# A change to a kernel

A Trainium2 kernel in raw Bass. Each change is traced through the code before it is run; then its result is given, and at the end why.

## The inputs

From the reference program:

~~~python
D_MODEL = 1024
BATCH = 1
SEQ = 256
DEPTH = 2
GRID_W = 64
A_HEADS = 4
A_DH = 64
B_HEADS = 8
B_DH = 64
NA_MAX_ROWS = 8
NA_COLS = 16
T5_BUCKETS = 32
T5_MAX_DIST = 128
Q_BLOCK = 128
C_HEADS = 4
C_DK = 128
C_DV = 256
C_GATE_RANK = 16
C_GATE_NORM = 16.0
C_CHUNK = 64
N_GROUPS = 4
EXP_PER_GROUP = 8
N_EXPERTS = N_GROUPS * EXP_PER_GROUP
TOP_K_IN_GROUP = 2
D_EXPERT = 512
EPS = 1e-6
MIX_WIDTH = A_HEADS * 2 * A_DH + B_HEADS * B_DH
EV_IN = 3 * A_HEADS * 2 * A_DH + 3 * B_HEADS * B_DH
OD_SIZES = (C_HEADS * C_DK, C_HEADS * C_DK, C_HEADS * C_DV, C_HEADS * C_DV, C_GATE_RANK, C_GATE_RANK)
OD_IN = sum(OD_SIZES)
N_EVEN = (DEPTH + 1) // 2
N_ODD = DEPTH // 2
kernel_name = "hybrid_diffattn_natten_gla_hmoe"
_drawn_inputs = setup_inputs
def setup_inputs(seed: int = 0) -> dict:
    key = jax.random.key(seed)
    ks = jax.random.split(key, 26)
    nrm = lambda k, shape, scale: jax.random.normal(k, shape, jnp.float32) * scale
    gain = lambda k, shape: 1.0 + nrm(k, shape, 0.02)
    return {
        'x': nrm(ks[0], (BATCH, SEQ, D_MODEL), 1.0),
        't5_bias': nrm(ks[1], (T5_BUCKETS, A_HEADS), 0.5),
        'norm_mix': gain(ks[2], (DEPTH, D_MODEL)),
        'norm_ffn': gain(ks[3], (DEPTH, D_MODEL)),
        'norm_final': gain(ks[4], (D_MODEL,)),
        'ev_w_in': nrm(ks[5], (N_EVEN, D_MODEL, EV_IN), D_MODEL ** -0.5),
        'ev_lambda': nrm(ks[6], (N_EVEN, 4, A_DH), 0.1),
        'ev_subln': gain(ks[7], (N_EVEN, 2 * A_DH)),
        'ev_rpb': nrm(ks[8], (N_EVEN, B_HEADS, 2 * NA_MAX_ROWS - 1, 2 * NA_COLS - 1), 0.5),
        'ev_w_out': nrm(ks[9], (N_EVEN, MIX_WIDTH, D_MODEL), MIX_WIDTH ** -0.5),
        'od_w_in': nrm(ks[10], (N_ODD, D_MODEL, OD_IN), D_MODEL ** -0.5),
        'od_w_gk_fwd': nrm(ks[11], (N_ODD, C_GATE_RANK, C_HEADS * C_DK), C_GATE_RANK ** -0.5),
        'od_b_gk_fwd': nrm(ks[12], (N_ODD, C_HEADS * C_DK), 0.1),
        'od_w_gk_bwd': nrm(ks[13], (N_ODD, C_GATE_RANK, C_HEADS * C_DK), C_GATE_RANK ** -0.5),
        'od_b_gk_bwd': nrm(ks[14], (N_ODD, C_HEADS * C_DK), 0.1),
        'od_out_norm': gain(ks[15], (N_ODD, C_DV)),
        'od_w_out': nrm(ks[16], (N_ODD, C_HEADS * C_DV, D_MODEL), (C_HEADS * C_DV) ** -0.5),
        'moe_w_grp': nrm(ks[17], (DEPTH, D_MODEL, N_GROUPS), D_MODEL ** -0.5),
        'moe_b_grp': nrm(ks[18], (DEPTH, N_GROUPS), 0.01),
        'moe_w_exp': nrm(ks[19], (DEPTH, D_MODEL, N_EXPERTS), D_MODEL ** -0.5),
        'moe_b_exp': nrm(ks[20], (DEPTH, N_EXPERTS), 0.01),
        'moe_w_gate': nrm(ks[21], (DEPTH, N_EXPERTS, D_MODEL, D_EXPERT), D_MODEL ** -0.5),
        'moe_w_up': nrm(ks[22], (DEPTH, N_EXPERTS, D_MODEL, D_EXPERT), D_MODEL ** -0.5),
        'moe_w_down': nrm(ks[23], (DEPTH, N_EXPERTS, D_EXPERT, D_MODEL), D_EXPERT ** -0.5),
    }
def setup_inputs(seed=0):
    import zlib
    import numpy as np
    out = dict(_drawn_inputs(seed))
    spreads = {}
    factors = {'norm_final': 2.869, 'od_b_gk_fwd': 2.71, 'od_out_norm': 3.193, 'moe_b_exp': 3.342}
    for name, (base, spread) in spreads.items():
        noise = np.random.default_rng([zlib.crc32(name.encode()), seed]).standard_normal(out[name].shape)
        drawn = base * np.exp(spread * noise) if base else spread * noise
        out[name] = __import__('jax').numpy.asarray(drawn.astype(out[name].dtype))
    for name, factor in factors.items():
        out[name] = (out[name] * factor).astype(out[name].dtype)
    return out
~~~

## The kernel

This version passes the check below. Parts that the changes do not touch are left out, as marked.

~~~python
from contextlib import ExitStack
import math
import concourse.bass as bass
import numpy as np
from concourse import mybir
OUTS = ["out"]
P = 128
F32 = mybir.dt.float32
I32 = mybir.dt.int32
ALU = mybir.AluOpType
ACT = mybir.ActivationFunctionType
AX_X = mybir.AxisListType.X
SEQ, D = 256, 1024
TILES = SEQ // P
KT = D // P
EPS = 1e-6
HALF = 512
# ... lines 18 to 21 left out
ROWS = SEQ // GRID_W
# ... lines 23 to 25 left out
C_HEADS, C_DK, C_DV, C_RANK, C_CHUNK = 4, 128, 256, 16, 64
# ... lines 27 to 31 left out
FT = D_EXPERT // P
QUARTER = D // 4
LAST_PARTS = ((0, 2), (2, 3), (3, 4))
KINDS = ("gate", "up", "down")
LIGHT, LIGHT_SLOTS = 3, 32
HEAVY, HEAVY_SLOTS = 2, 64
ROUND_SLOTS = LIGHT * LIGHT_SLOTS
# ... lines 39 to 41 left out
LIGHT_GROUPS = LIGHT_EXPERTS // GROUP
EARLY_GROUPS = LIGHT_GROUPS - 1
HEAVY_ROUND = 2 * EARLY_GROUPS
ROUNDS = HEAVY_ROUND + 3
LAST = ROUNDS - 1
MOE_GROUPS = LIGHT_GROUPS + 1
MAX_EXTRA = SEQ // LIGHT_SLOTS - 1
UNIT = 8 * HALF
IN_UNITS = 6
# ... lines 51 to 85 left out
def distance_rows(t5_bias):
    rel = np.arange(2 * SEQ) - (SEQ - 1)
    half, exact = T5_BUCKETS // 2, T5_BUCKETS // 4
# ... lines 89 to 93 left out
    at = P - 1 + np.arange(3 * P)[None, :] - np.arange(P)[:, None]
# ... lines 95 to 101 left out
        for rows, blocks in ((slice(0, EDGE_Q), (2 * t, 2 * t + 1)), (slice(EDGE_Q, P), (2, 1))):
# ... lines 103 to 128 left out
    for m, at in enumerate((0, 32)):
# ... lines 130 to 135 left out
def build(nc, A, out):
    ctx = ExitStack()
    with ctx:
        def sb(name, shape, dt=F32):
            return ctx.enter_context(nc.sbuf_tensor("sb_" + name, shape, dt))
        def sem(name):
            return ctx.enter_context(nc.semaphore(name))
        ctx.enter_context(nc.allow_non_contiguous_dma(reason="small strided constants"))
        x = sb("x", [P, TILES, D])
        hn = sb("hn", [P, TILES, D])
# ... lines 146 to 151 left out
        psum = ctx.enter_context(nc.psum_tensor("psum", [P, 8, HALF], F32))
        unit = [weights[:, u * UNIT:(u + 1) * UNIT] for u in range(IN_UNITS + 3)]
        SLOT = {"gate": 0, "up": 3, "down": 6}
        arena = weights[:, IN_UNITS * UNIT:]
        held = arena[:, 3 * UNIT:4 * UNIT]
        held_down = arena[:, 4 * UNIT:5 * UNIT]
        used = [0]
        def carve(n):
            used[0] += n
            assert used[0] <= ARENA, used[0]
            return arena[:, used[0] - n:used[0]]
        ident = cst[:, C_IDENT:C_IDENT + 128]
        tri = [cst[:, C_TRIF:C_TRIF + 128], cst[:, C_TRIB:C_TRIB + 128]]
        before = cst[:, C_RANKU:C_RANKU + 128]
# ... lines 166 to 178 left out
        gain = params[:, 0:4 * KT].rearrange("p (n j) -> p n j", n=4)
# ... lines 180 to 190 left out
        used[0] = 0
# ... lines 192 to 212 left out
        used[0] = 0
# ... lines 214 to 217 left out
        lg = carve(4 * HALF).rearrange("p (c n) -> p c n", c=4)
        GATE_ROW = 32
# ... lines 220 to 223 left out
        assert used[0] >= 3 * UNIT
        wgk = carve(HALF)
        wgf = carve(KT * (GATE_ROW + C_RANK)).rearrange("p (j c) -> p j c", j=KT)
        assert used[0] <= 4 * UNIT
        inv_row.append(carve(SEQ))
        att = carve(HALF)
        attm = carve(3 * SEQ).rearrange("p (b n) -> p b n", b=3)
        ktok = carve(2 * HALF).rearrange("p (b t m n) -> p b t m n", b=2, t=2, m=2)
        state = carve(2 * 2 * 3 * C_DV).rearrange("p (b m c n) -> p b m c n", b=2, m=2, c=3)
        o1 = hn
        lastg = tiny(2 * C_HEADS * 4).rearrange("p (m h c) -> p m h c", m=2, h=C_HEADS)
# ... lines 235 to 243 stand in the diff
        rt_b = carve(TILES * 32).rearrange("p (t c) -> p t c", t=TILES)
        rt_oh = carve(TILES * 4).rearrange("p (t c) -> p t c", t=TILES)
        rt_sel = carve(TILES * 8).rearrange("p (t c) -> p t c", t=TILES)
        rt_o1 = carve(TILES * 8).rearrange("p (t c) -> p t c", t=TILES)
        rt_o2 = carve(TILES * 8).rearrange("p (t c) -> p t c", t=TILES)
# ... lines 249 to 258 left out
        rt_from = carve(3 * LIGHT_EXPERTS).rearrange("p (k e) -> p k e", k=3)
        rt_c = carve(20)
        gfin = held[:, 0:D]
        y = hn
        in_full = [sem(f"in_full{c}") for c in range(IN_UNITS)]
        out_full = sem("out_full")
# ... lines 265 to 270 stand in the diff
        third_psum, third_done, third_scat, third_added = (
            sem("third_psum"), sem("third_done"), sem("third_scat"), sem("third_added"))
        x_loaded = [sem(f"x_loaded{t}") for t in range(TILES)]
        ident_loaded = sem("ident_loaded")
        cst_loaded = sem("cst_loaded")
# ... lines 276 to 296 left out
        proj_psum = sem("proj_psum")
# ... lines 298 to 322 left out
        class PassSems:
            def __init__(self, name, started, apart, held):
                self.started = started
                self.apart = apart
                self.held = held
                self.full = {kind: sem(f"{name}_{kind}_full") for kind in KINDS}
                self.used = {kind: sem(f"{name}_{kind}_used") for kind in KINDS}
                self.sel_done = sem(name + "_sel_done")
                self.gselT_psum = sem(name + "_gselT_psum")
# ... lines 332 to 337 stand in the diff
                self.hidT_done = sem(name + "_hidT_done")
                self.y0_psum = sem(name + "_y0_psum")
                self.y0_done = sem(name + "_y0_done")
                self.y1_done = sem(name + "_y1_done")
                self.scat_psum = sem(name + "_scat_psum")
                self.x_added = sem(name + "_x_added")
        main = PassSems("main", 0, {"gate": 1, "up": LIGHT, "down": 1 + LIGHT}, {"gate": 1, "up": 0, "down": 1})
        more = PassSems("more", 1, {"gate": 0, "up": 0, "down": 0}, {"gate": 0, "up": 0, "down": 0})
        past_if = sem("past_if")
        shifted = sem("shifted")
        SCATTER_BANKS = (5, 6, 5, 6)
# ... lines 349 to 354 stand in the diff
        def x_blocks(t, r):
            if (t, r) == (1, 0):
                return hid.rearrange("p (j t) -> p j t", j=4)
            return hT[:, 4 * r:4 * r + 4, t * P:(t + 1) * P]
        PROJ_UNITS = 12
        PAIR_BANKS = (2, 3, 0, 1)
        def head_A(h, t):
            at = (2 * (h % 2) + t) * P
            return psum[:, 6 + h // 2, at:at + P]
        MAIN_COLS = (slice(0, EDGE), slice(GRID_W - EDGE, GRID_W))
        MID_COLS = (slice(EDGE, EDGE + MIDDLE), slice(EDGE + MIDDLE, EDGE + 2 * MIDDLE))
# ... lines 366 to 371 left out
        OUT_HEADS = (slice(0, 2), slice(2, 3), slice(3, 4))
# ... lines 373 to 380 left out
        def _(sp):
            arena_free = ((o_psum, 8 + B_PAIRS), (o1T_done, 4))
            def mixer_weights(layer):
                for c in range(IN_UNITS):
                    if layer == 1:
                        sp.wait_ge(main.used[KINDS[c // 3]], ROUNDS)
                    at = 0
                    if layer == 0 and c == 0:
                        for b in range(2):
                            sp.dma_start(unit[c][:, at:at + D], w_ins[layer][c][:, at:at + D]
                                         ).then_inc(first_full[b], 16)
                            at += D
                    sp.dma_start(unit[c][:, at:UNIT], w_ins[layer][c][:, at:UNIT]).then_inc(in_full[c], 16)
                    if layer == 0 and c == 2:
                        sp.dma_start(lamrow, A["ev_lambda"].rearrange("l a d -> l (a d)").partition_broadcast(P)
                                     ).then_inc(tables_loaded, 16)
                        sp.dma_start(spread.rearrange("p t n -> p (t n)"), A["token_spread"]).then_inc(tables_loaded, 16)
                        sp.dma_start(biasA.rearrange("p h c -> p (h c)"),
                                     A["distance_rows"].rearrange("p h c -> p (h c)")).then_inc(tables_loaded, 16)
                if layer == 0:
# ... lines 401 to 409 stand in the diff
                    at = m * GATE_ROW
                    sp.dma_start(wgk[at:at + C_RANK, :], A[w][0]).then_inc(gates_loaded, 16)
                    sp.dma_start(wgk[at + C_RANK:at + C_RANK + 1, :], A[b]).then_inc(gates_loaded, 16)
            def final_gain():
                sp.dma_start(gfin, A["norm_final"].rearrange("(a n) -> a n", a=1).partition_broadcast(P)
                             ).then_inc(gfin_loaded, 16)
            def known(layer, kind, e, dst, done_sem):
# ... lines 417 to 438 stand in the diff
                        sp.wait_ge(quarter_used, 3 * layer + part + 1)
                    else:
                        sp.wait_ge(main.used["gate"], layer * ROUNDS + 1)
                    rows = slice(part * 2 * HALF, (part + 1) * 2 * HALF)
                    for k in range(1, LIGHT):
                        src = A["moe_w_gate"][layer, LIGHT + k].rearrange("(p j) n -> p (j n)", p=P)
                        sp.dma_start(unit[SLOT["gate"] + k][:, rows], src[:, rows]
                                     ).then_inc(main.full["gate"] if part == 3 else held_full, 16)
# ... lines 447 to 456 stand in the diff
            def later_round(layer, s, n, r, columns=False):
                if r == HEAVY_ROUND:
                    es = [expert_at(LIGHT_EXPERTS + k) for k in range(HEAVY)]
                else:
                    place = (r if r < HEAVY_ROUND else r - 1) * LIGHT
                    es = [expert_at(place + k) for k in range(LIGHT)]
                for kind in KINDS:
                    sp.wait_ge(s.used[kind], n)
                    w = A["moe_w_" + kind][layer]
                    if columns and kind == "up":
                        for half in range(2):
                            at = slice(half * 4 * HALF, (half + 1) * 4 * HALF)
                            for k, e in enumerate(es):
                                src = w[bass.ds(e, 1)].rearrange("e (p j) n -> p (e j n)", p=P)
                                sp.dma_start(unit[SLOT[kind] + k][:, at], src[:, at]).then_inc(last_up[half], 16)
                        continue
                    if columns and kind == "down":
                        for i, (first, end) in enumerate(LAST_PARTS):
                            at = slice(first * FT * QUARTER, end * FT * QUARTER)
                            for k, e in enumerate(es):
                                src = w[bass.ds(e, 1)].rearrange("e p n -> p (e n)")
                                sp.dma_start(unit[SLOT[kind] + k][:, at], src[:, at]).then_inc(last_full[i], 16)
                        continue
                    for k, e in enumerate(es):
                        rows = "e p n -> p (e n)" if kind == "down" else "e (p j) n -> p (e j n)"
                        src = w[bass.ds(e, 1)].rearrange(rows, **({} if kind == "down" else {"p": P}))
                        sp.dma_start(unit[SLOT[kind] + k], src).then_inc(s.full[kind], 16)
            for t in range(TILES):
                sp.dma_start(x[:, t], A["x"][0, t * P:(t + 1) * P, :]).then_inc(x_loaded[t], 16)
            for layer in range(2):
# ... lines 487 to 495 left out
                with sp.If(extra > 0):
                    for kind in KINDS:
                        sp.wait_ge(main.used[kind], layer * ROUNDS + HEAVY_ROUND + 1)
# ... lines 499 to 502 left out
                    for kind in KINDS:
                        sp.wait_ge(more.used[kind], (past + extra) * ROUNDS + 1)
# ... lines 505 to 514 left out
        def _(gp):
# ... lines 516 to 522 left out
            for t in range(TILES):
# ... lines 524 to 527 left out
                gp.tensor_copy(Vmid[rows], V0[rows, t, HALF:D]).then_inc(mid_done, 1)
        @block.scalar
        def _(act):
            act.dma_start(ident, A["ident"]).then_inc(ident_loaded, 16)
            act.dma_start(params, A["parameters"]).then_inc(params_loaded, 16)
            act.wait_ge(gp_done, 1)
            def square_sums(n):
                nc.scalar.activation(warm2, warm, ACT.Sqrt).then_inc(act_chain, 1)
                for k, (t, half) in enumerate(halves_in(n)):
# ... lines 537 to 541 left out
                    else:
                        act.wait_ge(main.x_added, 4 * ROUNDS * (n // 2) + (k + 1))
                    cols = slice(half * HALF, (half + 1) * HALF)
                    at = 4 * n + 2 * t + half
# ... lines 546 to 561 left out
            def mixer0():
# ... lines 563 to 577 left out
                def probs_B(v):
# ... lines 579 to 583 left out
                    for g in range(4):
                        at = 16 + 4 * v + g
                        nc.scalar.activation(pr[:, v % 2, g * P:(g + 1) * P], sc[:, v % 2, g * P:(g + 1) * P],
                                             ACT.Exp, bias=negmax[:, at:at + 1],
                                             accum_out=rowsum[:, at:at + 1]).then_inc(pr_done, 1)
# ... lines 589 to 621 left out
            def mixer1():
# ... lines 623 to 651 left out
                for h in range(C_HEADS):
                    half, t = h // 2, h % 2
                    act.wait_ge(proj_psum, 2 * IN_UNITS + 9 + h)
# ... lines 655 to 671 left out
            def expert_round(s, n, group=None, rows=ROUND_SLOTS, first=False):
                act.wait_ge(s.used["gate"], n + (1 + s.started))
                nc.scalar.activation(hid[0:rows], psum[0:rows, 0], ACT.Silu).then_inc(s.silu_done, 1)
# ... lines 675 to 679 left out
                nc.scalar.activation(ysel[0:rows, 0:HALF], psum[0:rows, 2], ACT.Copy).then_inc(s.y0_done, 1)
# ... lines 681 to 713 left out
        def _(dve):
# ... lines 715 to 723 left out
            def inverse(n, t):
                i = TILES * n + t
                first = 4 * n + 2 * t
                at = [halves_in(n).index((t, half)) for half in range(2)]
                dve.wait_ge(sumsq_done, 4 * n + at[0] + 1)
                chained(nc.vector.tensor_scalar(ms_part[:, i:i + 1], sumsq[:, first:first + 1], 1.0 / D, EPS,
                                                ALU.mult, ALU.add))
                dve.wait_ge(sumsq_done, 4 * n + at[1] + 1)
# ... lines 732 to 762 left out
            def mixer0():
                def projected(i):
                    dve.wait_ge(proj_psum, i + 1)
                    c, half = i // 2, i % 2
                    bank = psum[:, i % 2]
# ... lines 768 to 771 left out
                    elif c == 4:
                        raw = bank.rearrange("p (k r i h w) -> p k h r i w", k=2, r=ROWS, i=2, h=2)
                        inv = inv_row[0].rearrange("p (r i h w) -> p h r i w", r=ROWS, i=2, h=2)
                        for k in range(2):
                            dst = qkT[:, 12 + 2 * half + k, :].rearrange("p (h i r w) -> p h r i w", h=2, i=2, r=ROWS)
# ... lines 777 to 779 left out
                    elif c == 3:
                        raw = bank.rearrange("p (b r w) -> p b r w", b=2, r=ROWS)
                        inv = inv_row_q.rearrange("p (r w) -> p r w", r=ROWS)
                        for at, cols in QUERY_PARTS:
                            n = ROWS * (cols.stop - cols.start)
                            dst = qkT[:, 8 + 2 * half:10 + 2 * half, at:at + n].rearrange("p b (r w) -> p b r w", r=ROWS)
# ... lines 786 to 850 left out
                def placed_B(v):
                    dve.wait_ge(o_psum, 8 + v + 1)
                    o = psum[:, PAIR_BANKS[v], 0:SEQ].rearrange("p (t q) -> p t q", t=TILES)
                    dst = mixT[:, 4 + v].rearrange("p (r w) -> p r w", r=ROWS)
# ... lines 855 to 916 left out
            def mixer1():
# ... lines 918 to 926 left out
                def projected(i):
                    dve.wait_ge(proj_psum, 2 * IN_UNITS + i + 1)
                    bank = psum[:, i % 2]
                    if i < 4:
                        dst = (qT, kT)[i // 2][:, 2 * (i % 2):2 * (i % 2) + 2, :]
# ... lines 932 to 952 left out
                for m, last in ((0, C_CHUNK - 1), (1, 0)):
                    src = ep[:, :, m, :].rearrange("p h (c i) -> p h c i", i=C_CHUNK)[:, :, :, last]
                    dst = lastg[:, m]
# ... lines 956 to 974 left out
                def states(h, step):
                    dve.wait_ge(u_psum, 3 * h + step + 1)
                    for m in range(2):
# ... lines 978 to 980 left out
                        dst = state[:, h % 2, m, step]
                        if step == 0:
                            nc.vector.tensor_scalar(dst, u, e, None, ALU.mult).then_inc(u_read, 1)
# ... lines 984 to 987 left out
                    if step:
                        for m in range(2):
                            c = step if m == 0 else 3 - step
                            dst = state[:, h % 2, m, step]
# ... lines 992 to 1039 left out
            def route(layer):
# ... lines 1041 to 1061 left out
                chained(V.tensor_tensor(ex[:, :, 0:4], logit[:, :, 0:4], gmax.to_broadcast([P, 2, 4]), ALU.subtract))
                tmp = rt_b.rearrange("p t (e g) -> p t e g", g=4)
                chained(V.tensor_tensor(tmp, logit[:, :, 4:36].rearrange("p t (g e) -> p t e g", g=4),
                                        rt_oh.unsqueeze(2).to_broadcast([P, 2, 8, 4]), ALU.mult))
# ... lines 1066 to 1072 left out
                oh4 = rt_oh.unsqueeze(3).to_broadcast([P, 2, 4, 8])
                M4 = rt_M.rearrange("p t (g e) -> p t g e", g=4)
                G4 = rt_G.rearrange("p t (g e) -> p t g e", g=4)
                V.tensor_tensor(M4, oh4, rt_a[:, :, 0:8].unsqueeze(2).to_broadcast([P, 2, 4, 8]), ALU.mult
                                ).then_inc(mask_done, 1)
                R = rt_R
                dve.wait_ge(mask_done, layer + 1)
                chained(V.tensor_scalar(R, rt_M, -FAR, FAR, ALU.mult, ALU.add))
# ... lines 1081 to 1087 stand in the diff
                chained(V.tensor_scalar(w2, ex[:, :, 4:5], 1.0, None, ALU.add))
                chained(V.tensor_tensor(w2, w2, gsum, ALU.mult))
                chained(V.reciprocal(w1, w2))
                chained(V.tensor_tensor(w2, w1, ex[:, :, 4:5], ALU.mult))
                chained(V.tensor_tensor(rt_o1, rt_o1, w1.to_broadcast([P, 2, 8]), ALU.mult))
                chained(V.tensor_tensor(rt_o2, rt_o2, w2.to_broadcast([P, 2, 8]), ALU.mult))
                chained(V.tensor_tensor(rt_o1, rt_o1, rt_o2, ALU.add))
                chained(V.tensor_tensor(G4, oh4, rt_o1.unsqueeze(2).to_broadcast([P, 2, 4, 8]), ALU.mult))
                put_in_order(layer)
            def put_in_order(layer):
# ... lines 1098 to 1102 left out
                late = slice(GROUP, EXPERTS)
# ... lines 1104 to 1156 left out
            heavy_sel = sel[:, :, 0:P].rearrange("p t (e s) -> p t e s", e=HEAVY)
            light_iota = iota[:, 0:LIGHT_SLOTS].unsqueeze(1).unsqueeze(1).to_broadcast([P, TILES, GROUP, LIGHT_SLOTS])
            heavy_iota = iota.unsqueeze(1).unsqueeze(1).to_broadcast([P, TILES, HEAVY, HEAVY_SLOTS])
            def plain_one_hot(s, ranks, g):
                nc.vector.tensor_tensor(light_sel, light_iota, light_shape(ranks, g), ALU.is_equal
                                        ).then_inc(s.sel_done, 1)
            def plain_heavy(s, ranks):
                nc.vector.tensor_tensor(heavy_sel, heavy_iota, heavy_shape(ranks), ALU.is_equal
                                        ).then_inc(s.sel_done, 1)
            def weighted_one_hot(s, gn, g):
                dve.wait_ge(s.gath_psum, gn * 4 + 4)
                nc.vector.tensor_tensor(light_sel, light_sel, light_shape(rt_G, g), ALU.mult).then_inc(s.sel_done, 1)
            def weighted_heavy(s, gn):
                dve.wait_ge(s.gath_psum, gn * 4 + 4)
                nc.vector.tensor_tensor(heavy_sel, heavy_sel, heavy_shape(rt_G), ALU.mult).then_inc(s.sel_done, 1)
            def gathered(layer, s, gn, slots=GROUP_SLOTS):
                for b in range(4):
                    dve.wait_ge(s.gath_psum, gn * 4 + (b + 1))
                    nc.vector.tensor_tensor(
                        hsel[:, 2 * b:2 * b + 2, 0:slots],
# ... lines 1177 to 1182 stand in the diff
                    nc.vector.tensor_tensor(
                        hsel[:, 4 * b:4 * b + 4, h * ROUND_SLOTS:(h + 1) * ROUND_SLOTS],
                        psum[:, GATHER_BANKS[2 * h + b], 0:4 * ROUND_SLOTS].rearrange("p (j s) -> p j s", j=4),
                        gain[:, 2 * layer + 1, 4 * b:4 * b + 4].unsqueeze(2).to_broadcast([P, 4, ROUND_SLOTS]),
                        ALU.mult).then_inc(s.hsel_done, 1)
            def gated_hidden(s, n, rows=ROUND_SLOTS):
                dve.wait_ge(s.silu_done, n + 1)
                dve.wait_ge(s.used["up"], n + (1 + s.started))
                nc.vector.tensor_tensor(hid[0:rows], hid[0:rows], psum[0:rows, 1], ALU.mult).then_inc(s.hid_done, 1)
            def second_half(s, n, rows=ROUND_SLOTS):
                dve.wait_ge(s.used["down"], n + (1 + s.started))
                nc.vector.tensor_copy(ysel[0:rows, HALF:D], psum[0:rows, 3]).then_inc(s.y1_done, 1)
            def add_round(s, n, quarters=range(4)):
                for i in quarters:
                    half, t = i // 2, i % 2
                    dve.wait_ge(s.scat_psum, n * 4 + (i + 1))
                    xs = x[:, t, half * HALF:(half + 1) * HALF]
                    nc.vector.tensor_tensor(xs, xs, psum[:, SCATTER_BANKS[i]], ALU.add).then_inc(s.x_added, 1)
# ... lines 1201 to 1222 left out
            def early_rounds(layer, s, ranks, k):
                def group(g, alone=False, before_heavy=False):
# ... lines 1225 to 1230 left out
                    else:
                        light_rounds(s, (ranks, g + 1), r, gn, following="light", alone=alone,
                                     first=layer if alone else None)
# ... lines 1234 to 1245 left out
            def final_rounds(layer, s, ranks, k):
# ... lines 1247 to 1258 left out
                dve.wait_ge(s.used["down"], r + 2)
# ... lines 1260 to 1263 left out
            dve.sem_inc(main.x_added, 4)
            dve.sem_inc(more.x_added, 4)
            dve.wait_ge(params_loaded, 16)
            gains(0)
            for layer in range(2):
# ... lines 1269 to 1271 left out
                early_rounds(layer, main, rt_R, layer)
                extra, past = further(dve, layer)
                dve.wait_ge(main.x_added, 4 * (layer * ROUNDS + HEAVY_ROUND + 1) + 4)
                with dve.If(extra > 0):
                    with dve.Fori(0, extra) as it:
                        rest = rt_new[:, 0:TILES]
                        for cols, slots in ((slice(0, LIGHT_EXPERTS), LIGHT_SLOTS),
                                            (slice(LIGHT_EXPERTS, EXPERTS), HEAVY_SLOTS)):
                            nc.vector.tensor_scalar(rest[:, :, cols], rest[:, :, cols], -float(slots), None, ALU.add
                                                    ).then_inc(shifted, 1)
                        dve.wait_ge(shifted, (past + it) * 2 + 2)
# ... lines 1283 to 1289 stand in the diff
                    dve.sem_inc(past_if, 1)
                final_rounds(layer, main, rt_R, layer)
                if layer == 0:
                    gains(1)
            dve.wait_ge(gfin_loaded, 16)
# ... lines 1295 to 1298 left out
        def _(pe):
            def mm(o, l, r, start, stop):
                return nc.tensor.matmul(o, l, r, start=start, stop=stop, skip_group_check=True)
            def turn_h(layer, halves):
                for t, r in halves:
# ... lines 1304 to 1306 left out
                    else:
                        pe.wait_ge(main.x_added, 4 * ROUNDS + 2 * r + t + 1)
# ... lines 1309 to 1338 left out
            def column_tokens(j, i):
                if j == 0:
                    pe.wait_ge(hTc_done, KT)
                return hTc[:, j, i * P:(i + 1) * P]
            def project(layer, c, i, group, step, by_token, free=None):
                if c == layer == i == 0:
                    pe.wait_ge(first_full[step], 16)
                elif i == step == 0 or (c == layer == step == 0):
# ... lines 1347 to 1349 left out
                if by_token:
                    w = unit[c].rearrange("p (j n) -> p j n", j=KT)
                    for j in range(4 * step, 4 * step + 4):
                        ins = mm(psum[:, group % 2], by_token(j, i), w[:, j, :], j == 0, j == KT - 1)
                else:
                    w = unit[c].rearrange("p (b j n) -> p b j n", b=4, j=KT)
                    for j in range(KT):
                        ins = mm(psum[:, group % 2, step * SEQ:(step + 1) * SEQ], w[:, 2 * i + step, j], hT[:, j, :],
                                 j == 0, j == KT - 1)
                if step == 1:
# ... lines 1360 to 1366 stand in the diff
                        if i == 0 and at == hook_at:
                            hook()
                        if i == 3 and at == 0:
                            turn_x(layer, 0, 0)
                            turn_x(layer, 0, 1)
                        if i == 3 and at == 4:
# ... lines 1373 to 1376 left out
                        if i == 0 and at in turned:
                            pe.wait_ge(*turned[at])
                        ins = mm(psum[:, 4 + i], mixT[:, b, t * P:(t + 1) * P],
                                 w[b // 4][:, b % 4, half * HALF:(half + 1) * HALF], at == 0, at == 7)
                    ins.then_inc(out_psum, 1)
            def mixer0():
# ... lines 1383 to 1413 left out
                def turn(u):
# ... lines 1415 to 1417 left out
                    src = dif[:, u % 2] if u < 8 else pr[:, u % 2]
# ... lines 1419 to 1479 left out
            def mixer1():
# ... lines 1481 to 1489 left out
                def gates(c):
                    t, m = c // 2, c % 2
                    rows = slice(m * GATE_ROW, m * GATE_ROW + C_RANK + 1)
                    mm(psum[:, 2 + c], gT[rows, t * P:(t + 1) * P], wgk[rows, :], True, True).then_inc(lx_psum, 1)
# ... lines 1494 to 1582 left out
            def route(layer):
# ... lines 1584 to 1590 left out
                mm(psum[:, 3, 0:64], before, rt_M.rearrange("p t e -> p (t e)"), True, False)
                mm(psum[:, 3, 32:64], ones, rt_M[:, 0, :], False, True).then_inc(rank_psum, 1)
                mm(psum[:, 2, 64:96], ones, rt_M[:, 0, :], True, False)
                mm(psum[:, 2, 64:96], ones, rt_M[:, 1, :], False, True).then_inc(rank_psum, 1)
            def gather(s, gn, after, slots=GROUP_SLOTS):
                pe.wait_ge(s.sel_done, gn * 2 + 1)
                for b in range(4):
                    if b == 1 or b == 2:
                        pe.wait_ge(s.x_added, after * 4 + (b + 2))
                    elif b == 3:
                        pe.wait_ge(s.hsel_done, gn * 4 + 1)
                    for jj in range(2):
                        j = 2 * b + jj
                        for t in range(TILES):
# ... lines 1605 to 1610 stand in the diff
                    bank = GATHER_BANKS[2 * h + b]
                    if bank in SCATTER_BANKS:
                        pe.wait_ge(s.x_added, after * 4 + (3 + SCATTER_BANKS.index(bank)))
                    if h and b:
                        pe.wait_ge(s.hsel_done, gn * 4 + 1)
                    for jj in range(4):
                        j = 4 * b + jj
                        for t in range(TILES):
                            ins = mm(psum[:, bank, jj * ROUND_SLOTS:(jj + 1) * ROUND_SLOTS],
                                     hn[:, t, j * P:(j + 1) * P], sel[:, t, h * ROUND_SLOTS:(h + 1) * ROUND_SLOTS],
                                     t == 0, t == TILES - 1)
                    ins.then_inc(s.gath_psum, 1)
            def turn_gates(s, gn, rows):
                pe.wait_ge(s.sel_done, gn * 2 + 2)
                for h in range(2 if rows == ROUND_SLOTS else 1):
                    for t in range(TILES):
                        ins = nc.tensor.transpose(psum[0:rows, 7, (2 * h + t) * P:(2 * h + t + 1) * P],
                                                  sel[:, t, h * rows:(h + 1) * rows], ident)
                ins.then_inc(s.gselT_psum, 1)
            def scatter(s, n, h, half, rows=ROUND_SLOTS):
                pe.wait_ge((s.y0_done, s.y1_done)[half], n + 1)
                for t in range(TILES):
                    i = 2 * half + t
                    pe.wait_ge(s.x_added, n * 4 + (i + 3))
                    mm(psum[:, SCATTER_BANKS[i]], gselT[0:rows, h, t * P:(t + 1) * P],
                       ysel[0:rows, half * HALF:(half + 1) * HALF], True, True).then_inc(s.scat_psum, 1)
            def last_columns(s, k, n, h, us):
                def multiply(i, done_sem):
                    first, end = LAST_PARTS[i]
                    pe.wait_ge(last_full[i], 16 * LIGHT * (k + 1))
                    ws = [down_columns(u, first, end - first) for u in us]
                    for f in range(FT):
                        for e in range(LIGHT):
                            at = f * ROUND_SLOTS + e * LIGHT_SLOTS
# ... lines 1645 to 1647 left out
                    ins.then_inc(done_sem, 1)
                def scatter_quarter(q, banks, t, done_sem):
                    mm(psum[:, banks[t], 0:QUARTER], gselT[0:ROUND_SLOTS, h, t * P:(t + 1) * P],
                       ysel[0:ROUND_SLOTS, q * QUARTER:(q + 1) * QUARTER], True, True).then_inc(done_sem, 1)
# ... lines 1652 to 1656 left out
                for t in range(TILES):
                    pe.wait_ge(s.x_added, n * 4 + (t + 5))
# ... lines 1659 to 1664 left out
            def expert_round(s, k, r, gn, h, heavy=False, holds=False, first=False, frees=False, prior=True, turn=False, ahead=None,
                             columns=False):
                n = k * ROUNDS + r
                experts, slots = (HEAVY, HEAVY_SLOTS) if heavy else (LIGHT, LIGHT_SLOTS)
                rows = experts * slots
                after_heavy = not heavy and isinstance(r, int) and r > HEAVY_ROUND
                def arrived(kind):
                    apart = s.apart[kind]
                    loads = k * (EXPERTS - apart) + (r * LIGHT + experts)
                    if after_heavy:
                        loads = loads - (LIGHT - HEAVY)
                    if not first:
                        loads = loads - s.held[kind]
                    pe.wait_ge(s.full[kind], loads * 16)
                def expand(kind, bank):
                    ws = [unit[SLOT[kind] + e].rearrange("p (j n) -> p j n", j=KT) for e in range(experts)]
                    if kind == "gate" and holds:
                        pe.wait_ge(held_full, 16 * (1 + 3 * (LIGHT - 1)) * (k + 1))
                        ws[0] = held.rearrange("p (j n) -> p j n", j=KT)
                    if kind == "up" and holds:
                        pe.wait_ge(up_half_full, 16 * LIGHT * (k + 1))
# ... lines 1686 to 1695 stand in the diff
                        elif kind == "gate" and h and j == 0:
# ... lines 1697 to 1703 stand in the diff
                        if kind == "up" and frees and j == KT // 2 - 1:
                            ins.then_inc(up_half_used, 1)
                    ins.then_inc(s.used[kind], 1)
                expand("gate", 0)
                if prior:
                    scatter(s, n - 1, 1 - h, 0)
                    scatter(s, n - 1, 1 - h, 1)
                if turn and not first:
                    turn_gates(s, gn, rows)
                expand("up", 1)
                pe.wait_ge(s.hid_done, n + 1)
                for f in range(FT):
                    ins = nc.tensor.transpose(psum[:, 4, f * rows:(f + 1) * rows],
                                              hid[0:rows].rearrange("p (c f) -> p f c", f=FT)[:, f, :],
                                              ident[0:rows, 0:rows])
                ins.then_inc(s.hidT_psum, 1)
                if first:
                    gather_round(s, gn, n, 1)
# ... lines 1722 to 1732 left out
                else:
                    for half in range(2):
                        ws = [down_columns(u, 2 * half, 2) for u in us]
                        for f in range(FT):
                            for e in range(experts):
                                at = f * rows + e * slots
                                ins = mm(psum[slots * e:slots * (e + 1), 2 + half].rearrange("p (q n) -> p q n", q=2),
                                         hidT[:, at:at + slots], ws[e][:, f], f == 0, f == FT - 1)
                        ins.then_inc((s.y0_psum, s.used["down"])[half], 1)
                if columns and k == 0:
                    turn_h(1, halves_in(2)[2:4])
                if first:
                    turn_gates(s, gn, rows)
                if turn:
                    pe.wait_ge(s.gselT_done, gn + 1)
            def early_rounds(s, k, held_gate=False):
                def group(g, first=False, last=False):
# ... lines 1750 to 1756 stand in the diff
                group(EARLY_GROUPS - 1, last=True)
                expert_round(s, k, HEAVY_ROUND, k * MOE_GROUPS + EARLY_GROUPS, 0, heavy=True, turn=True)
                for half in range(2):
                    scatter(s, k * ROUNDS + HEAVY_ROUND, 0, half, P)
            def final_rounds(s, k, columns=False):
                gn = k * MOE_GROUPS + EARLY_GROUPS + 1
                gather(s, gn, k * ROUNDS + HEAVY_ROUND + 1)
                expert_round(s, k, HEAVY_ROUND + 1, gn, 0, prior=False, turn=True)
                expert_round(s, k, LAST, gn, 1, columns=columns)
                if not columns:
                    for half in range(2):
                        scatter(s, k * ROUNDS + LAST, 1, half)
            for kind in KINDS:
                pe.sem_inc(more.used[kind], 1)
            pe.wait_ge(ident_loaded, 16)
            for layer in range(2):
# ... lines 1773 to 1781 left out
                with pe.If(extra > 0):
                    pe.wait_ge(main.x_added, 4 * (layer * ROUNDS + HEAVY_ROUND + 1) + 4)
# ... lines 1784 to 1786 left out
                    pe.wait_ge(more.x_added, (past + extra) * (4 * ROUNDS) + 4)
# ... lines 1788 to 1791 left out
def kernel(**inputs):
# ... lines 1793 to 1811 left out
    A = {n: nc.dram_tensor(n, a.shape, F32, kind="ExternalInput").ap() for n, a in arrays.items()}
# ... lines 1813 to 1816 left out
~~~

## The check

Each version is built for the chip and then run in the instruction-level simulator with its race detector on. The run must end, and the outputs must be finite and agree with the reference within bounds. A version can fail by a data race, a semaphore race, a deadlock, NaN or inf, wrong values, a read of memory that it has not written, or a refusal by the build. The simulator fills memory that was never written with NaN and refuses most reads of bytes that still belong to an earlier tile.

## Change 1, to the kernel above

~~~diff
--- before.py
+++ after.py
@@ -235,9 +235,10 @@
         used[0] = 5 * UNIT
         hsel = hT
         sel = carve(TILES * GROUP_SLOTS).rearrange("p (t s) -> p t s", t=TILES)
+        hid = carve(HALF)
+        up_rows = arena[:, used[0]:used[0] + UNIT // 2]
         gselT = carve(2 * SEQ).rearrange("p (h t) -> p h t", h=2)
         ysel = carve(D)
-        hid = carve(HALF)
         hidT = carve(HALF)
         rt_logit = carve(TILES * 36).rearrange("p (t c) -> p t c", t=TILES)
         rt_a = carve(TILES * 32).rearrange("p (t c) -> p t c", t=TILES)
@@ -265,6 +266,7 @@
         held_full = sem("held_full")
         held_down_full = sem("held_down_full")
         quarter_used, up_half_used, up_half_full = sem("quarter_used"), sem("up_half_used"), sem("up_half_full")
+        up_rows_full = sem("up_rows_full")
         first_full = [sem(f"first_full{b}") for b in range(2)]
         last_full = [sem(f"last_full{i}") for i in range(len(LAST_PARTS))]
         last_up = [sem(f"last_up{h}") for h in range(2)]
@@ -332,6 +334,8 @@
                 self.gselT_done = sem(name + "_gselT_done")
                 self.gath_psum = sem(name + "_gath_psum")
                 self.hsel_done = sem(name + "_hsel_done")
+                self.early_gath = sem(name + "_early_gath")
+                self.early_hsel = sem(name + "_early_hsel")
                 self.silu_done = sem(name + "_silu_done")
                 self.hid_done = sem(name + "_hid_done")
                 self.hidT_psum = sem(name + "_hidT_psum")
@@ -349,6 +353,7 @@
         GATHER_BANKS = (7, 5, 6, 7)
         w_ins = [A["ev_w_in_units"], A["od_w_in_units"]]
         w_outs = [A["ev_w_out_units"], A["od_w_out_units"]]
+        OUT_UNITS = (3, 4)
         TURN_ORDER = [[(0, 0), (0, 1), (1, 0), (1, 1)], [(0, 0), (1, 0), (0, 1), (1, 1)]]
         def halves_in(n):
             return TURN_ORDER[0] if n % 2 else TURN_ORDER[min(n, 1)]
@@ -401,9 +406,12 @@
                     sp.dma_start(wr.rearrange("p l b c -> p (l b c)"), A["router"]).then_inc(cst_loaded, 16)
                     sp.dma_start(cst[:, P:C_END], A["cst"]).then_inc(cst_loaded, 16)
                     sp.dma_start(biasB.rearrange("p v n -> p (v n)"), A["window_bias"]).then_inc(biasB_loaded, 16)
-                for h in range(2):
-                    sp.wait_ge(proj_psum, 2 * IN_UNITS * layer + 2 * h + 2)
-                    sp.dma_start(unit[h], w_outs[layer][h]).then_inc(out_full, 16)
+                for c in range(LIGHT):
+                    sp.wait_ge(proj_psum, 2 * IN_UNITS * layer + 2 * c + 2)
+                    known(layer, "gate", c, unit[SLOT["gate"] + c], main.full["gate"])
+                for h, c in enumerate(OUT_UNITS):
+                    sp.wait_ge(proj_psum, 2 * IN_UNITS * layer + 2 * c + 2)
+                    sp.dma_start(unit[c], w_outs[layer][h]).then_inc(out_full, 16)
             def gate_weights():
                 sp.dma_start(wgf.rearrange("p j c -> p (j c)"), A["od_low_rank"]).then_inc(gates_loaded, 16)
                 for m, (w, b) in enumerate((("od_w_gk_fwd", "od_b_gk_fwd"), ("od_w_gk_bwd", "od_b_gk_bwd"))):
@@ -417,22 +425,24 @@
                 w = A["moe_w_" + kind][layer, e]
                 src = w if kind == "down" else w.rearrange("(p j) n -> p (j n)", p=P)
                 sp.dma_start(dst, src).then_inc(done_sem, 16)
+            def half_rows(layer, kind, e, half, dst, done_sem):
+                src = A["moe_w_" + kind][layer, e].rearrange("(p j) n -> p (j n)", p=P)
+                sp.dma_start(dst, src[:, half * (UNIT // 2):(half + 1) * (UNIT // 2)]).then_inc(done_sem, 16)
             def expert_at(place):
                 return sp.value_load(order[0:1, place:place + 1], min_val=0, max_val=EXPERTS - 1)
             def first_round(layer):
-                sp.wait_ge(proj_psum, 2 * IN_UNITS * layer + 6)
-                known(layer, "gate", 2, unit[SLOT["gate"] + 2], main.full["gate"])
-                for k in range(LIGHT):
-                    sp.wait_ge(proj_psum, 2 * IN_UNITS * layer + 8 + 2 * k)
-                    known(layer, "up", k, unit[SLOT["up"] + k], main.full["up"])
+                sp.wait_ge(proj_psum, 2 * IN_UNITS * layer + 12)
+                known(layer, "up", 2, unit[SLOT["up"] + 2], main.full["up"])
                 sp.wait_ge(*arena_free[layer])
                 for k in range(LIGHT):
                     known(layer, "down", k, unit[SLOT["down"] + k], main.full["down"])
                 known(layer, "gate", LIGHT, held, held_full)
                 known(layer, "down", LIGHT, held_down, held_down_full)
+                half_rows(layer, "up", 0, 0, up_rows, up_rows_full)
                 sp.wait_ge(out_psum, 4 * layer + 4)
-                for k in range(2):
-                    known(layer, "gate", k, unit[SLOT["gate"] + k], main.full["gate"])
+                half_rows(layer, "up", 0, 1, unit[SLOT["up"]][:, UNIT // 2:UNIT], main.full["up"])
+                known(layer, "up", 1, unit[SLOT["up"] + 1], main.full["up"])
+                half_rows(layer, "up", LIGHT, 0, unit[SLOT["up"]][:, 0:UNIT // 2], up_half_full)
             def second_round(layer):
                 for part in range(4):
                     if part < 3:
@@ -447,10 +457,9 @@
                 for half, (done_sem, count, full) in enumerate(((up_half_used, layer + 1, up_half_full),
                                                                 (main.used["up"], layer * ROUNDS + 1, main.full["up"]))):
                     sp.wait_ge(done_sem, count)
-                    rows = slice(half * 4 * HALF, (half + 1) * 4 * HALF)
-                    for k in range(LIGHT):
-                        src = A["moe_w_up"][layer, LIGHT + k].rearrange("(p j) n -> p (j n)", p=P)
-                        sp.dma_start(unit[SLOT["up"] + k][:, rows], src[:, rows]).then_inc(full, 16)
+                    for k in range(0 if half else 1, LIGHT):
+                        half_rows(layer, "up", LIGHT + k, half,
+                                  unit[SLOT["up"] + k][:, half * (UNIT // 2):(half + 1) * (UNIT // 2)], full)
                 sp.wait_ge(main.used["down"], layer * ROUNDS + 1)
                 for k in range(1, LIGHT):
                     known(layer, "down", LIGHT + k, unit[SLOT["down"] + k], main.full["down"])
@@ -1081,7 +1090,7 @@
                 dve.wait_ge(rank_psum, 2 * layer + 1)
                 chained(V.tensor_tensor(R, R, psum[:, 3, 0:64].rearrange("p (t e) -> p t e", t=2), ALU.add))
                 plain_one_hot(main, rt_R, 0)
-                gathered_round(layer, main, layer * MOE_GROUPS, 0)
+                gathered_pairs(layer, main, layer * MOE_GROUPS, layer)
                 dve.wait_ge(exp_route, layer + 1)
                 gsum, w1, w2 = rt_s[:, :, 3:4], rt_s[:, :, 4:5], rt_s[:, :, 5:6]
                 chained(V.tensor_reduce(gsum, ex[:, :, 0:4], AX_X, ALU.add))
@@ -1177,6 +1186,18 @@
                         psum[:, GATHER_BANKS[b], 0:2 * slots].rearrange("p (j s) -> p j s", j=2),
                         gain[:, 2 * layer + 1, 2 * b:2 * b + 2].unsqueeze(2).to_broadcast([P, 2, slots]),
                         ALU.mult).then_inc(s.hsel_done, 1)
+            def gathered_pairs(layer, s, gn, k):
+                for b in range(4):
+                    if b % 2:
+                        dve.wait_ge(s.gath_psum, gn * 4 + (b // 2 + 1))
+                    else:
+                        dve.wait_ge(s.early_gath, k * 2 + (b // 2 + 1))
+                    nc.vector.tensor_tensor(
+                        hsel[:, 2 * b:2 * b + 2, 0:ROUND_SLOTS],
+                        psum[:, GATHER_BANKS[b // 2], (b % 2) * 2 * ROUND_SLOTS:(b % 2 + 1) * 2 * ROUND_SLOTS].rearrange(
+                            "p (j s) -> p j s", j=2),
+                        gain[:, 2 * layer + 1, 2 * b:2 * b + 2].unsqueeze(2).to_broadcast([P, 2, ROUND_SLOTS]),
+                        ALU.mult).then_inc(s.hsel_done if b % 2 else s.early_hsel, 1)
             def gathered_round(layer, s, gn, h):
                 for b in range(2):
                     dve.wait_ge(s.gath_psum, gn * 4 + (2 * h + b + 1))
@@ -1283,7 +1304,7 @@
                         dve.sem_inc(past_if, 1)
                         k = past + it
                         plain_one_hot(more, rest, 0)
-                        gathered_round(layer, more, k * MOE_GROUPS, 0)
+                        gathered_pairs(layer, more, k * MOE_GROUPS, k)
                         early_rounds(layer, more, rest, k)
                         final_rounds(layer, more, rest, k)
                     dve.wait_ge(more.x_added, (past + extra) * (4 * ROUNDS) + 4)
@@ -1360,7 +1381,7 @@
                     ins.then_inc(proj_psum, 1)
             def project_out(layer, blocks, turned, hook_at, hook):
                 pe.wait_ge(out_full, 32 * (layer + 1))
-                w = [unit[h].rearrange("p (b n) -> p b n", b=4) for h in range(2)]
+                w = [unit[c].rearrange("p (b n) -> p b n", b=4) for c in OUT_UNITS]
                 for i in range(4):
                     t, half = i // 2, i % 2
                     for at, b in enumerate(blocks):
@@ -1605,6 +1626,17 @@
                             ins = mm(psum[:, GATHER_BANKS[b], jj * slots:(jj + 1) * slots],
                                      hn[:, t, j * P:(j + 1) * P], sel[:, t, 0:slots], t == 0, t == TILES - 1)
                     ins.then_inc(s.gath_psum, 1)
+            def gather_pair(s, gn, after, b):
+                if b == 0:
+                    pe.wait_ge(s.sel_done, gn * 2 + 1)
+                bank = GATHER_BANKS[b // 2]
+                if b % 2 == 0 and bank in SCATTER_BANKS:
+                    pe.wait_ge(s.x_added, after * 4 + (3 + SCATTER_BANKS.index(bank)))
+                for j in (2 * b, 2 * b + 1):
+                    for t in range(TILES):
+                        ins = mm(psum[:, bank, (j % 4) * ROUND_SLOTS:(j % 4 + 1) * ROUND_SLOTS],
+                                 hn[:, t, j * P:(j + 1) * P], sel[:, t, 0:ROUND_SLOTS], t == 0, t == TILES - 1)
+                ins.then_inc(s.gath_psum if b % 2 else s.early_gath, 1)
             def gather_round(s, gn, after, h):
                 pe.wait_ge(s.sel_done, gn * 2 + 1)
                 for b in range(2):
@@ -1686,10 +1718,17 @@
                     by_rows = columns and kind == "up"
                     if not by_rows:
                         arrived(kind)
+                    first_rows = up_rows.rearrange("p (j n) -> p j n", j=KT // 2)
+                    if kind == "up" and frees:
+                        pe.wait_ge(up_rows_full, 16 * (k + 1))
                     for j in range(KT):
                         if by_rows and j % 4 == 0:
                             pe.wait_ge(last_up[j // 4], 16 * LIGHT * (k + 1))
+                        if kind == "gate" and first and j in (2, 4):
+                            gather_pair(s, gn, k * ROUNDS, j // 2 + 1)
                         if kind == "gate" and first and j % 4 == 0:
+                            pe.wait_ge(s.early_hsel, k * 2 + (j // 4 + 1))
+                        elif kind == "gate" and first and j % 4 == 2:
                             pe.wait_ge(s.hsel_done, gn * 4 + (j // 4 + 1))
                         elif kind == "gate" and h == 0 and not first and j % 2 == 0:
                             pe.wait_ge(s.hsel_done, gn * 4 + (j // 2 + 1))
@@ -1697,7 +1736,8 @@
                             pe.wait_ge(s.hsel_done, gn * 4 + 4)
                         for e in range(experts):
                             at = h * rows + e * slots
-                            ins = mm(psum[slots * e:slots * (e + 1), bank], hsel[:, j, at:at + slots], ws[e][:, j, :],
+                            w = first_rows if kind == "up" and frees and e == 0 and j < KT // 2 else ws[e]
+                            ins = mm(psum[slots * e:slots * (e + 1), bank], hsel[:, j, at:at + slots], w[:, j, :],
                                      j == 0, j == KT - 1)
                         if kind == "gate" and frees and j % 2 and j < KT - 1:
                             ins.then_inc(quarter_used, 1)
@@ -1750,7 +1790,8 @@
                     gn = k * MOE_GROUPS + g
                     expert_round(s, k, g * 2, gn, 0, first=first, frees=first and held_gate, prior=not first, turn=True)
                     expert_round(s, k, g * 2 + 1, gn, 1, ahead=P if last else GROUP_SLOTS, holds=first and held_gate)
-                gather_round(s, k * MOE_GROUPS, k * ROUNDS, 0)
+                for b in range(2):
+                    gather_pair(s, k * MOE_GROUPS, k * ROUNDS, b)
                 group(0, first=True)
                 with pe.Fori(1, EARLY_GROUPS - 1) as g:
                     group(g)
~~~

### Trace

1. The diff, hunk by hunk:
   - Carve: `hid` moves to just after `sel`. `up_rows` is a 2048-column view with no carve of its own. `gselT`, `ysel` and `hidT` follow.
   - New semaphores: `up_rows_full`, `early_gath`, `early_hsel`. `OUT_UNITS = (3, 4)` is new.
   - SP: gate experts 0..2 load into units 0..2 after their projections. Output weights load into units 3 and 4.
   - `first_round`: up 2 early, up 0 in halves, up 1 late, and the first half of expert LIGHT's up into unit 3. `second_round` skips that piece.
   - DVE: `gathered_pairs` replaces `gathered_round(..., 0)`, in both passes.
   - PE: `project_out` reads units 3 and 4. `gather_pair` replaces `gather_round(..., 0)`, with pairs 2 and 3 issued inside the gate expansion. Up reads `first_rows`.

2. Space. `UNIT` = 8*512 = 4096, so `up_rows` is 2048 columns. After it `used` is unchanged, and gselT 512 + ysel 1024 + hidT 512 = 2048, so the alias covers exactly those three. The total carved is unchanged.

3. Does anything write those three while `up_rows` is needed? In the first round PE runs gate, up, waits `hid_done`, transposes into bank 4 with `hidT_psum`, and calls `turn_gates` at the end (`if first`). The copies into hidT, gselT and ysel follow `hidT_psum`, `gselT_psum` and `y0_psum`, all incremented by PE instructions after up. The Trainium skill (TensorE) says matmuls complete in program order, so the reads of `up_rows` are finished. `hid`, which Silu writes earlier, now lies outside the view. Closed for the round.

4. Is the DMA into `up_rows` early enough to hit mixer data? It waits `arena_free`: o_psum 12 or o1T_done 4. In mixer1 the printed carves after `wgf` sum to 256+512+768+1024+3072 = 5632 from at most 4*UNIT = 16384, ending by 22016. `up_rows` starts at 20480+384+512 = 21376, so `state` could overlap. `state` feeds the head outputs, and o1T_done 4 comes after all four heads. The mixer0 carves are left out, so nothing is concluded there.

5. Unit lifetimes. Unit c is free at proj_psum 12*layer+2c+2: gates wait 2, 4, 6; output weights wait 8, 10; up 2 waits 12. `project` increments once per group, two groups per unit, which matches. Units 3 and 4 are rewritten only after out_psum 4*layer+4, when `project_out` has finished with `w`. Pieces `b // 4` 0 and 1 map to units 3 and 4 with 4 blocks each. Closed.

6. Can SP block itself? In layer 1 `mixer_weights` now waits proj_psum up to 22 before returning, against 16 before. If `gate_weights()` were called only after it, PE might need gates_loaded first. The call site is left out, so this remains undecided.

7. Load counts. Gate: 3 loads, and `arrived` asks for (3)*16 with `first`. Up: expert 2, second half of expert 0, expert 1 = 3, asked 48. Round 1: `range(0 if half else 1, LIGHT)` gives 2 first halves plus the early one = 3, and up_half_full is awaited at 48*(k+1). Second halves: 3 on main.full, total 6, as asked. `up_rows_full` is 16 per layer and k is the layer in the main pass. Layer 1 adds the usual 29 per layer. Closed.

8. Up data. For e == 0 and j < 4 PE reads `first_rows` (expert 0, rows j 0..3). For j 4..7 it reads unit 3 columns 2048..4095, loaded from source half 1. The first half of unit 3 belongs to expert 3, which round 1 reads after up_half_full. The overflow pass has `frees` false and keeps whole units. Closed.

9. Pair counts. gn = 0: b = 0 and 2 increment `early_gath` to 1, 2; b = 1 and 3 increment `gath_psum` to 1, 2. The later `gather_round(..., 1)` adds 3 and 4. `early_hsel` and `hsel_done` follow the same scheme. Gate waits: j=0 early 1, j=2 hsel 1, j=4 early 2, j=6 hsel 2. Pair 2 is issued at j=2 and pair 3 at j=4, each before its hsel wait. k=1 starts at 2 on the early semaphores and at gn*4 on the others. In the overflow pass k is `past + it` on both sides. No cycle and no missed wait.

10. hsel values: pair b holds j = 2b, 2b+1; PSUM columns (j % 4)*96 match `(b % 2) * 2 * ROUND_SLOTS`. Starting pair 1 in bank 7 clears bits and not data, by the Trainium skill (PSUM), and pair 0 is finished. Values are right.

11. Banks in time. `GATHER_BANKS[b // 2]` gives bank 7 for pairs 0 and 1, and bank 5 for pairs 2 and 3. Before the group, PE runs `for b in range(2): gather_pair(...)`. Pair 0's last matmul increments `early_gath`. Pair 1 has b % 2 = 1, so it takes neither the sel wait nor the x_added wait. PE goes straight on to write bank 7 columns 192..383.

12. Meanwhile DVE holds `dve.wait_ge(s.early_gath, k * 2 + 1)` and is released to read bank 7 columns 0..191 on all 128 partitions. Does anything keep pair 1's four matmuls away from that read? Pair 1 waits for nothing, and DVE does not wait for `gath_psum` until its own b = 1. The bytes are disjoint, but the bank and all four quadrants are shared. The Trainium skill (PSUM) says a TensorE write and a VectorE read of one bank and quadrant at once raise an error and corrupt reads even at disjoint columns. The removed `gather_round(..., 0)` path had DVE wait on a bank's `gath_psum`, after its four blocks.

13. Pairs 2 and 3 repeat it in bank 5: at j = 4 PE issues pair 3 before waiting `early_hsel` 2, so the DVE read of pair 2 may still be running. The j=2 and j=3 gate matmuls in between do not wait for it. Reuse of bank 7 by `gather_round(..., 1)` is safe: it waits hsel_done gn*4+1, which follows both DVE reads.

14. Weighing. Counts, aliases and data close. The first fault met is the unordered PE write and DVE read of bank 7 at the opening gather of layer 0, with pair 1 back to back behind the releasing increment. It fails if the check works by bank, and would pass if only bytes were compared. The SP wait of step 6 and the mixer0 arena of step 4 rest on unseen lines. The forecast is a PSUM bank conflict.

Verdict before the run: it fails with a data race (chance of passing: 42 in 100).

### Result

The version failed with a data race.

~~~text
PsumBankConflict: PSUM bank conflict (core 0): DVE READ(psum) and the earlier PE WRITE(psum) both use PSUM bank 7, partitions 0-31, and nothing orders them: the earlier instruction is PE instruction #387 and engine DVE is only synchronized with PE instructions through #383.
Prior Instruction I-5847 :  PE Matmult out=[dt.float32@psum_set+3872:[[4096, 128], [1, 96]]] in=[dt.float32@sb_weights_set+45248:[[49152, 128], [1, 96]], dt.float32@sb_hn_set+1408:[[2048, 128], [1, 128]]] start_tensor_calc=False stop_tensor_calc=True tile_size=(128, 128) tile_position=(0, 0)  update:S[main_gath_psum]++1
Current Instruction I-3464 : DVE TensorTensor wait:S[main_early_gath]>=1 out=[dt.float32@sb_hT_set:[[2048, 128], [256, 2], [1, 96]]] in=[dt.float32@psum_set+3584:[[4096, 128], [1, 192]], dt.float32@sb_small_set+58:[[256, 128], [1, 2], [0, 96]]] op=AluOpType.mult  update:S[main_early_hsel]++1
~~~

## Trying a fix

Steps 11 to 13 found this fault. PE #387, updating `main_gath_psum`, is pair 1's last matmul at bank 7 column 288; DVE I-3464, released by `main_early_gath` >= 1, is synchronized only through #383, pair 0's end. A bank per pair separates them, and pairs 2 and 3 likewise.

~~~diff
--- before.py
+++ after.py
@@ -1195,6 +1195,5 @@
                     nc.vector.tensor_tensor(
                         hsel[:, 2 * b:2 * b + 2, 0:ROUND_SLOTS],
-                        psum[:, GATHER_BANKS[b // 2], (b % 2) * 2 * ROUND_SLOTS:(b % 2 + 1) * 2 * ROUND_SLOTS].rearrange(
-                            "p (j s) -> p j s", j=2),
+                        psum[:, GATHER_BANKS[b], 0:2 * ROUND_SLOTS].rearrange("p (j s) -> p j s", j=2),
                         gain[:, 2 * layer + 1, 2 * b:2 * b + 2].unsqueeze(2).to_broadcast([P, 2, ROUND_SLOTS]),
                         ALU.mult).then_inc(s.hsel_done if b % 2 else s.early_hsel, 1)
@@ -1630,10 +1629,10 @@
                 if b == 0:
                     pe.wait_ge(s.sel_done, gn * 2 + 1)
-                bank = GATHER_BANKS[b // 2]
-                if b % 2 == 0 and bank in SCATTER_BANKS:
+                bank = GATHER_BANKS[b]
+                if bank in SCATTER_BANKS:
                     pe.wait_ge(s.x_added, after * 4 + (3 + SCATTER_BANKS.index(bank)))
                 for j in (2 * b, 2 * b + 1):
                     for t in range(TILES):
-                        ins = mm(psum[:, bank, (j % 4) * ROUND_SLOTS:(j % 4 + 1) * ROUND_SLOTS],
+                        ins = mm(psum[:, bank, (j % 2) * ROUND_SLOTS:(j % 2 + 1) * ROUND_SLOTS],
                                  hn[:, t, j * P:(j + 1) * P], sel[:, t, 0:ROUND_SLOTS], t == 0, t == TILES - 1)
                 ins.then_inc(s.gath_psum if b % 2 else s.early_gath, 1)
~~~

Pairs take banks 7, 5, 6, 7. Pair 3 reuses bank 7 only after the `early_hsel` wait at j = 0, and the waits at j = 4 and j = 6 cover both banks before `gather_round(..., 1)`. Semaphore counts stay. Bank 6 is taken earlier, guarded by `x_added` + 4, as in `gather`. What remains is the aliasing of `up_rows` and the moved `hid` with left-out mixer buffers, and the left-out call order on SP. Chance of passing: 77 in 100.

The patched version passed the check.

The run confirms that giving each two successive pairs different banks clears the check (pairs 0 and 3 share bank 7, with the `early_hsel` wait between them), with the loads and aliases of the change kept; it was not run on a chip. The patch cures the fault and adds no wait for pair 0's read before pair 1. In exchange, pairs 1 and 2 each take an `x_added` wait, where only pair 2 took one before, so bank 5 is claimed before the gate expansion and bank 6 within it. The patched lines serve all four pairs, so their effect on pairs 2 and 3 was not tested alone.

## Why change 1 failed

The deciding rule comes from the message and from the Trainium skill's PSUM page: a TensorE write and a VectorE read are kept apart by bank and quadrant, not by address. Before the change, the four blocks of a bank ended in one `gath_psum` increment, DVE read the bank only after it, and the next gather went to another bank. On a chip, an overlap in time raises `PSUM_COLLISION` and can corrupt the read, by the same page; not run.

The trace in hindsight. The forecast was right. Steps 11 and 12 decided it, and they hold.

In step 4 the arithmetic holds: `assert used[0] <= 4 * UNIT` stands just before the carves it sums. Its statement that `o1T_done` 4 comes after all four heads rests on left-out lines, so it is unproved there.

Steps 4 and 6 leaned on left-out lines; the patched version keeps those loads, which settles both doubts for the simulator. Step 13's repeat in bank 5 follows from the printed code, but no run showed it alone. The patched version removes it as well, with pair 2 in bank 6 and pair 3 in bank 7.

To carry over. When a PSUM gather is split so that VectorE starts on the first part earlier, check that the next TensorE write, even to other columns, goes to another bank, or to other quadrants of that bank, or waits for that read. The same holds for a read by ScalarE.
